# A change to a kernel

A Trainium2 kernel in raw Bass. Each change is traced through the code before it is run; then its result is given, and at the end why.

## The inputs

From the reference program:

~~~python
D_MODEL = 1024
BATCH = 1
SEQ = 512
DEPTH = 1
CHUNK = 64
POOL_WINDOWS = (2, 4, 8, 16)
POOL_GROUPS = len(POOL_WINDOWS)
D_POOL = D_MODEL // 2
POOL_GC = D_POOL // POOL_GROUPS
RWKV_HEAD = 64
D_RWKV = D_MODEL
RWKV_HEADS = D_RWKV // RWKV_HEAD
D_DECAY_LORA = 64
D_AAA_LORA = 64
D_GATE_LORA = 160
D_FF = 4 * D_MODEL
N_BRANCH = 2
D_SHIFTED = 3 * D_RWKV + D_DECAY_LORA + D_AAA_LORA + D_GATE_LORA
D_IN = D_POOL + D_SHIFTED + N_BRANCH * D_MODEL
SHIFT_SPLITS = (D_RWKV, 2 * D_RWKV, 3 * D_RWKV, 3 * D_RWKV + D_DECAY_LORA,
                3 * D_RWKV + D_DECAY_LORA + D_AAA_LORA)
ALPHA = (2 * DEPTH) ** 0.25
BETA = (8 * DEPTH) ** -0.25
LN_EPS = 1e-5
GN_EPS = 64e-5
kernel_name = "hybrid_pool_rwkv7_adaln_deepnorm"
_drawn_inputs = setup_inputs
def setup_inputs(seed: int = 0) -> dict:
    key = jax.random.key(seed)
    ks = jax.random.split(key, 28)
    L = DEPTH
    def nrm(k, shape, scale):
        return jax.random.normal(k, shape, jnp.float32) * scale
    return {
        "x": nrm(ks[0], (BATCH, SEQ, D_MODEL), 1.0),
        "c": nrm(ks[1], (BATCH, D_MODEL), 1.0),
        "w_ada": nrm(ks[2], (L, D_MODEL, 6 * D_MODEL), 0.5 * D_MODEL ** -0.5),
        "b_ada": nrm(ks[3], (L, 6 * D_MODEL), 0.02),
        "w_in": nrm(ks[4], (L, D_MODEL, D_IN), D_MODEL ** -0.5),
        "mu_shift": jax.random.uniform(ks[5], (L, D_SHIFTED), jnp.float32),
        "pool_mix": nrm(ks[6], (L, POOL_GROUPS, POOL_GC, POOL_GC), POOL_GC ** -0.5),
        "pool_scale": 1.0 + nrm(ks[7], (L, D_POOL), 0.1),
        "w_pool_up": nrm(ks[8], (L, D_POOL, D_MODEL), D_POOL ** -0.5),
        "w0": jax.random.uniform(ks[9], (L, D_RWKV), jnp.float32, -4.0, 1.0),
        "w_decay_up": nrm(ks[10], (L, D_DECAY_LORA, D_RWKV), 0.5 * D_DECAY_LORA ** -0.5),
        "a0": nrm(ks[11], (L, D_RWKV), 0.5),
        "w_aaa_up": nrm(ks[12], (L, D_AAA_LORA, D_RWKV), 0.5 * D_AAA_LORA ** -0.5),
        "w_gate_up": nrm(ks[13], (L, D_GATE_LORA, D_RWKV), D_GATE_LORA ** -0.5),
        "k_k": 0.85 + nrm(ks[14], (L, D_RWKV), 0.05),
        "k_a": 1.0 + nrm(ks[15], (L, D_RWKV), 0.05),
        "r_k": nrm(ks[16], (L, RWKV_HEADS, RWKV_HEAD), 0.1),
        "gn_g": 1.0 + nrm(ks[17], (L, D_RWKV), 0.05),
        "gn_b": nrm(ks[18], (L, D_RWKV), 0.02),
        "w_rwkv_up": nrm(ks[19], (L, D_RWKV, D_MODEL), D_RWKV ** -0.5),
        "w_out": nrm(ks[20], (L, D_MODEL, D_MODEL), BETA * D_MODEL ** -0.5),
        "ln1_g": 1.0 + nrm(ks[21], (L, D_MODEL), 0.05),
        "ln1_b": nrm(ks[22], (L, D_MODEL), 0.02),
        "w_ff1": nrm(ks[23], (L, D_MODEL, D_FF), D_MODEL ** -0.5),
        "w_ff2": nrm(ks[24], (L, D_FF, D_MODEL), BETA * D_FF ** -0.5),
        "ln2_g": 1.0 + nrm(ks[25], (L, D_MODEL), 0.05),
        "ln2_b": nrm(ks[26], (L, D_MODEL), 0.02),
    }
def setup_inputs(seed=0):
    import zlib
    import numpy as np
    out = dict(_drawn_inputs(seed))
    spreads = {}
    factors = {'w_decay_up': 5.059,
     'k_k': 8.0,
     'k_a': 5.424,
     'gn_g': 7.825,
     'gn_b': 28.394,
     'ln1_b': 2.713,
     'ln2_b': 2.806,
     'pool_scale': 3.348}
    for name, (base, spread) in spreads.items():
        noise = np.random.default_rng([zlib.crc32(name.encode()), seed]).standard_normal(out[name].shape)
        drawn = base * np.exp(spread * noise) if base else spread * noise
        out[name] = __import__('jax').numpy.asarray(drawn.astype(out[name].dtype))
    for name, factor in factors.items():
        out[name] = (out[name] * factor).astype(out[name].dtype)
    return out
~~~

## The kernel

This version passes the check below. Parts that the changes do not touch are left out, as marked.

~~~python
import itertools
from contextlib import ExitStack
import concourse.bass as bass
from concourse import mybir
P = 128
ALU = mybir.AluOpType
ACT = mybir.ActivationFunctionType
AX_X = mybir.AxisListType.X
F32 = mybir.dt.float32
F32R = mybir.dt.float32r
def build(nc, x, c, w_ada, b_ada, w_in, mu_shift, pool_mix, pool_scale, w_pool_up, w0, w_decay_up, a0,
          w_aaa_up, w_gate_up, k_k, k_a, r_k, gn_g, gn_b, w_rwkv_up, w_out, ln1_g, ln1_b, w_ff1, w_ff2,
          ln2_g, ln2_b, out):
    S, D = x.shape[1], x.shape[2]
    KT = D // P
    TB = S // P
    H = r_k.shape[1]
    N = r_k.shape[2]
    PAIRS = H * N // P
    C = 64
# ... lines 21 to 36 left out
    with ctx:
# ... lines 38 to 43 left out
        def sem(name):
            if name not in sems:
                sems[name] = ctx.enter_context(nc.semaphore(name))
            return sems[name]
        xrows, res = same_place(("xrows", [P, TB, D], F32), ("res", [P, KT, S], F32))
# ... lines 49 to 51 left out
        h2_hi, = same_place(("h2_hi", [P, KT, S], F32R))
        y = sb("y", [P, KT, S])
        RING = 2
        w_raw = [sb(f"w_raw{s}", [P, KT, P]) for s in range(RING)]
        w_hi = [sb(f"w_hi{s}", [P, KT, P], F32R) for s in range(RING)]
        w_lo = [sb(f"w_lo{s}", [P, KT, P], F32R) for s in range(RING)]
# ... lines 58 to 72 left out
        ident = sb("ident", [P, P])
# ... lines 74 to 82 left out
        mod = sb("mod", [P, 48])
# ... lines 84 to 112 left out
        h2_lo, = same_place(("h2_lo", [P, KT, S], F32R))
# ... lines 114 to 128 left out
        mix_hi, mix_lo = sb("mix_hi", [P, KT, S], F32R), sb("mix_lo", [P, KT, S], F32R)
        small = sb("small", [P, 64])
        stat = sb("stat", [P, 2 * TB, 6])
        b_low = [ctx.enter_context(nc.psum_tensor(f"bank{b}", [P, 512], F32)) for b in range(2)]
        pset = [ctx.enter_context(nc.psum_tensor(f"set{s}", [P, 2, 512], F32)) for s in range(3)]
        bank = [b_low[0][:, :], b_low[1][:, :]] + [pset[b // 2][:, b % 2, :] for b in range(6)]
# ... lines 135 to 140 left out
        def h2_f32(f):
            return (t2[:, :], t3[:, :], left[:, 0, :], left[:, 1, :])[f % 4]
# ... lines 143 to 155 left out
        def by_half(t, rows=slice(0, P)):
            return Q[rows, t * BPT:(t + 1) * BPT, :].rearrange("p (h g c) v -> p g h (c v)", h=2, g=2)
        def one_g(t, g, rows=slice(0, P)):
# ... lines 159 to 201 left out
        def wait_set_free(eng, name, it):
# ... lines 203 to 216 left out
            elif prev == "mod":
# ... lines 218 to 249 left out
        K_UP = len(srcs)
# ... lines 251 to 260 left out
            plan((K_RU, K_PU), n, ups(n))
        K_OUT = len(srcs)
        NOUT = KT
        srcs += [None] * NOUT
        K_FF = len(srcs)
        DFF = w_ff1.shape[2]
        NU = DFF // (4 * P)
# ... lines 268 to 274 stand in the diff
        def slot_of(k):
            if k < K_UP:
                return k % 2
            if k < K_FF:
                return (2, 0, 1)[(k - K_UP) % 3]
            return SLOT[k - K_FF]
        ring_raws = itertools.cycle((0, 1, 2))
        def raw_slot_of(k):
            if k < K_UP:
                return k % 2
            if srcs[k] is not None:
                return next(ring_raws) if k < K_FF else CHUNK_RAW[k - K_FF]
            return 3 + (k - K_OUT) % 3 if k < K_FF else FORM_RAW[FORMS[k - K_FORM]]
        raw_of = [raw_slot_of(k) for k in range(len(srcs))]
        before, seen = [], {}
        for k in range(len(srcs)):
            before.append(seen.get(slot_of(k)))
            seen[slot_of(k)] = k
# ... lines 293 to 334 left out
        for g, at in enumerate(((2, 3), (4, 5, 7), (8, 9, 10, 11), (12, 13, 14, 15, 16))):
# ... lines 336 to 338 left out
        def col(idx, rows=P):
            return params[0:rows, idx:idx + 1]
        def der(idx, rows=P):
            return derived[0:rows, idx:idx + 1]
# ... lines 343 to 347 left out
        def part_of(k, buf):
            return cut_to(k, buf[slot_of(k)])
        def two_by(tile):
            return tile[:, :, :].rearrange("p k n -> p (k n)").rearrange("p (i f) -> p i f", i=2)
        def load_chunk(sp, k):
            if raw_before[k] is not None:
                sp.wait_ge(sem("lo_ready"), raw_before[k] + 1)
            if raw_of[k] == 7:
                sp.wait_ge(sem("w_used"), K_PU[KT - 1] + 1)
            sp.dma_start(raw_part(k), srcs[k]).then_inc(sem(f"w_in{raw_of[k]}"), 16)
        LAST_FORM = dict(B11="T2", B12="T3", B21="T4", B22="B22")
        def load_out(sp, o):
            z, at = o // 4, o % 4
            if o >= 3:
                sp.wait_ge(sem("lo_ready"), K_OUT + o - 3 + 1)
            src = w_out[0, 2 * P * at:2 * P * (at + 1), z * S:(z + 1) * S].rearrange("(i p) f -> p i f", p=P)
            sp.dma_start(two_by(w_raw[3 + o % 3]), src).then_inc(sem(f"w_in{3 + o % 3}"), 16)
        def load_quarter(sp, u, name):
# ... lines 366 to 370 left out
            elif name == "B22":
                sp.wait_ge(sem("w_used"), K_PU[KT - 1] + 1)
            else:
                sp.wait_ge(sem("lo_ready"), K_OUT + {"B11": 6, "B12": 7, "B21": 5}[name] + 1)
            src = w_ff2[0, (4 * u + 2 * i) * P:(4 * u + 2 * i + 2) * P, z * S:(z + 1) * S].rearrange("(i p) f -> p i f", p=P)
            sp.dma_start(two_by(w_raw[raw]), src).then_inc(sem(f"w_in{raw}"), 16)
# ... lines 377 to 381 left out
        OUT_BANKS = ((4, 5, 0, 1), (2, 3, 6, 7))
# ... lines 383 to 385 left out
        def lup_next(sp, n):
            for q in range(2):
                if n >= 1:
                    wait_made(sp, f"lora{q}", n - 2)
                cols = slice((2 * n + q) * P, (2 * n + q + 1) * P)
                sp.dma_start(lup[0:DW, q, 0, :], w_decay_up[0, :, cols]).then_inc(sem("lup_in"), 16)
                sp.dma_start(lup[DW:P, q, 0, :], w_aaa_up[0, :, cols]).then_inc(sem("lup_in"), 16)
        def gup_next(sp, n):
            if n >= 1:
                wait_made(sp, "gate", n)
            for q in range(2):
                cols = slice((2 * n + q) * P, (2 * n + q + 1) * P)
# ... lines 398 to 403 stand in the diff
            if m in LO_BY_DVE and (unit or m > 3):
                eng.wait_ge(sem("lo_by_dve"), units * 5 + (5 * unit + m - 3))
            elif unit == 0 and m < 4:
                eng.wait_ge(sem("lo_ready"), K_FF + m + 1)
            elif m < 4:
                eng.wait_ge(sem("lo_ready"), units * 6 + (K_FF + 4 + 6 * (unit - 1) + 4 + m + 1))
            else:
                eng.wait_ge(sem("lo_ready"), units * 6 + (K_FF + 4 + 6 * unit + m - 7 + 1))
        def loop_link(eng, counts, q, per, step):
            base, seen = {name: counts.get(name, 0) for name in per}, {}
            def link(ins, name=None):
                name = name or step
                seen[name] = seen.get(name, 0) + 1
                ins.then_inc(sem(name), 1)
                eng.wait_ge(sem(name), q * per[name] + (base[name] + seen[name]))
# ... lines 419 to 423 left out
        def _(sp):
            def prow(ap):
                return ap.rearrange("o (r f) -> (o r) f", f=P)
            rows = [(0, rows1["b_ada"], prow(b_ada)), (0, rows1["mu"], prow(mu_shift[:, 0:26 * P])), (0, rows1["w0"], prow(w0)),
# ... lines 428 to 432 left out
            for q in range(2 * KT):
# ... lines 434 to 438 left out
                if 2 <= q < 2 + len(rows):
                    tab, at, src = rows[q - 2]
                    sp.dma_start(ptab[at:at + src.shape[0], tab, 0:src.shape[1]], src).then_inc(sem("params_in"), 16)
                sp.dma_start(ada[q % NADA][:, :], w_ada[0, kt * P:(kt + 1) * P, sec * D:(sec + 1) * D]).then_inc(sem(f"ada_in{q % NADA}"), 16)
                if q == KT - 1:
                    for j in range(TB):
                        sp.dma_start(xtok[:, j, :], x[0, j * P:(j + 1) * P, :]).then_inc(sem("x_in"), 16)
            for tab, at, src in rows[2 * KT - 2:]:
# ... lines 447 to 451 left out
            for k in range(RING, K_UP):
# ... lines 453 to 458 left out
            for k in (K_UP, K_UP + 1):
# ... lines 460 to 495 left out
            sp.wait_ge(sem("stored"), 16 * TB)
        @block.gpsimd
        def _(pool):
            counts = {}
            def link(ins, name=None):
                key = name or "pool_step"
                counts[key] = counts.get(key, 0) + 1
                ins.then_inc(sem(key), 1)
                pool.wait_ge(sem(key), counts[key])
# ... lines 505 to 524 left out
            for z in range(2):
                half = slice(z * C, (z + 1) * C)
# ... lines 527 to 541 left out
            def split_lo(k):
                pool.wait_ge(sem("hi_ready"), k + 1)
                link(pool.tensor_tensor(part_of(k, w_lo), raw_part(k), part_of(k, w_hi).bitcast(F32), ALU.subtract), "lo_ready")
            for k in range(2):
                split_lo(k)
            for f in range(1, KT, 2):
                pool.wait_ge(sem("h_f32"), f + 1)
                pool.wait_ge(sem("h_hi_ready"), f + 1)
                link(pool.tensor_tensor(h_lo[:, f, :], hf[f % 4][:, :], h_hi[:, f, :].bitcast(F32), ALU.subtract), "h_lo_by_pool")
            pool.wait_ge(sem("h_lo_by_dve"), KT // 2)
            for k in range(2, 5):
                split_lo(k)
            def over_tokens(dc):
                return dc[:, :, :, :].rearrange("p h g c -> p (h g c)").unsqueeze(2).to_broadcast([P, 16, C])
            def y_low(m):
                pool.wait_ge(sem("y_hi_ready"), m + 1)
                link(pool.tensor_tensor(y_lo[:, m, :], y[:, m, :], y_hi[:, m, :].bitcast(F32), ALU.subtract), "y_lo_ready")
            def slot(it, s):
# ... lines 560 to 573 left out
                if it == QUADS and s in (2, 5):
                    for m in range(s - 2, s + 1):
                        y_low(m)
                if splitting(it, s) is not None:
                    split_lo(splitting(it, s))
            for it in range(-1, QUADS + 1):
                for s in range(SLOTS):
# ... lines 581 to 594 stand in the diff
                pool.wait_ge(sem("hi_ready"), K_FF + m + 1)
                link(pool.tensor_tensor(w_lo[SLOT[m]][:, :, :], w_raw[FORM_RAW[FORMS[m - 4]]][:, :, :], w_hi[SLOT[m]][:, :, :].bitcast(F32),
                                        ALU.subtract), "lo_ready")
            with pool.Fori(0, NU - 1) as q:
                again = loop_link(pool, counts, q, {"lo_ready": 6}, "pool_step")
                for m in (0, 1, 7, 8, 9, 10):
                    pool.wait_ge(sem("hi_ready"), q * PER + (K_FF + PER + m + 1))
                    raw = w_raw[CHUNK_RAW[m] if m < 4 else FORM_RAW[FORMS[m - 4]]]
                    again(pool.tensor_tensor(w_lo[SLOT[m]][:, :, :], raw[:, :, :], w_hi[SLOT[m]][:, :, :].bitcast(F32), ALU.subtract), "lo_ready")
# ... lines 604 to 608 left out
        def _(act):
            counts = {}
            def link(ins, name=None):
                key = name or "act_step"
                counts[key] = counts.get(key, 0) + 1
                ins.then_inc(sem(key), 1)
                act.wait_ge(sem(key), counts[key])
            def split_hi(k):
                if K_OUT <= k < K_FF:
                    act.wait_ge(sem("scaled"), k - K_OUT + 1)
# ... lines 619 to 626 left out
                if before[k] is not None:
                    act.wait_ge(sem("w_used"), before[k] + 1)
                link(act.activation(part_of(k, w_hi), raw_part(k), ACT.Copy), "hi_ready")
                assert counts["hi_ready"] == k + 1
            def shift_first(k, dst, mucol, rows=P):
                act.wait_ge(sem("w_used"), k + 1)
                link(act.activation(dst, in_bank(k)[0:rows, :], ACT.Copy, scale=der(OMM + mucol, rows)), "kept")
            act.dma_start(crow[:, :], c.rearrange("o (r f) -> (o r) f", f=P)).then_inc(sem("c_in"), 16)
            act.wait_ge(sem("c_cols"), 1)
            link(act.activation(derived[:, CS:CS + KT], derived[:, CCOL:CCOL + KT], ACT.Tanh, scale=0.5), "c_tanh")
            for k in range(2):
                split_hi(k)
            for f in range(KT):
                act.wait_ge(sem("h_f32"), f + 1)
                link(act.activation(h_hi[:, f, :], hf[f % 4][:, :], ACT.Copy), "h_hi_ready")
            for k, (dst, mucol, rows) in enumerate(((xwa, 24, P), (xg0, 25, P), (xg1, 26, DG1))):
                shift_first(k, dst[0:rows, :], mucol, rows)
# ... lines 644 to 647 left out
                else:
                    link(act.activation(dst[0:rows, :], dst[0:rows, :], ACT.Tanh, scale=0.5), "lora_act")
            def keep(tile, name, it):
                wait_made(act, name, it)
                link(act.activation(by_half(tile), psum_flat(set_of(name)), ACT.Copy), "act_kept")
# ... lines 653 to 709 left out
            def gate_tanh(n, m):
                k = (K_GP, K_GR)[m][n]
                act.wait_ge(sem("w_used"), k + 1)
# ... lines 713 to 726 left out
            def slot(it, s):
# ... lines 728 to 740 left out
                elif k is not None and k < K_GATE:
                    g = k - NCHUNK
                    act.wait_ge(sem("w_used"), k + 1)
# ... lines 744 to 804 left out
                if tail and s == 13:
# ... lines 806 to 808 left out
                    for q in range(2):
                        m = 2 * (it - 1) + q
                        link(act.activation(y[:, m, :], pset[set_of("yT")][:, q, :], ACT.Identity, scale=col(rows1["gn_g"] + m),
                                            bias=col(P + rows2["gn_b"] + m)), "y_turned")
# ... lines 813 to 840 left out
            def pool_scaled(g):
# ... lines 842 to 844 left out
                link(act.activation(lnv[:, :], bank[4 + g % 2], ACT.Copy, scale=col(P + 8 + g)), "pool_scaled")
                link(act.activation(mp_hi[:, g, :], lnv[:, :], ACT.Copy), "mp_hi_ready")
            def high_raw(link, n):
                i = n % 2
                if n % 4 < 2:
                    link(act.activation(a_hi[:, 0, i, :], left[:, i, 0:S // 2], ACT.Copy), "a_hi")
                else:
                    link(act.activation(a_hi[:, 2:4, i, :], halves(right(n)), ACT.Copy), "a_hi")
            def high_sums(link, n, units=0):
                i = n % 2
                act.wait_ge(sem("a_summed"), units * 4 + (n + 1))
                if n % 4 < 2:
                    link(act.activation(a_hi[:, 1, i, :], a_sum[:, 0, :], ACT.Copy), "a_hi")
                else:
                    link(act.activation(a_hi[:, 4:7, i, :], a_sum[:, 1:4, :], ACT.Copy), "a_hi")
            def mixed_hi(n):
                act.wait_ge(sem("mix_sum"), n + 1)
                link(act.activation(mix_hi[:, n, :], f1[:, :], ACT.Copy), "mixed_hi")
            for m in (PAIRS - 2, PAIRS - 1):
                y_high(m)
            split_hi(K_UP)
# ... lines 866 to 869 left out
            split_hi(K_UP + 1)
            for g in range(2, GP):
                pool_scaled(g)
            split_hi(K_UP + 2)
# ... lines 874 to 876 left out
            for n in range(1, KT):
# ... lines 878 to 882 left out
                if n + 3 == KT - 1:
                    for j in range(TB):
                        act.dma_start(xrows[:, j, :], x[0, j * P:(j + 1) * P, :]).then_inc(sem("x_again"), 16)
                split_hi(K_RU[n] + 3)
                if n == KT - 3:
                    act.wait_ge(sem("x_again"), 16 * TB)
                    for j in range(TB):
                        link(act.activation(xrows[:, j, :], xrows[:, j, :], ACT.Copy, scale=ALPHA), "rows_ready")
                split_hi(K_PU[n] + 3)
                mixed_hi(n)
            link(act.activation(small[:, 57:58], ones_col[:, :], ACT.Copy, scale=LN_EPS))
            link(act.activation(small[:, 56:57], ones_col[:, :], ACT.Sqrt))
            for o in range(3, NOUT):
                split_hi(K_OUT + o)
            for m in range(2):
                split_hi(K_FF + m)
            def root(g, stage):
                act.wait_ge(sem("ln_spread"), 2 * stage + g + 1)
                variances = small[:, 20 + 4 * g:24 + 4 * g].rearrange("p (j two) -> p j two", two=2)[:, :, 1]
                link(act.activation(small[:, 32 + 2 * g:34 + 2 * g], variances, ACT.Sqrt, bias=small[:, 57:58]), "ln_std")
# ... lines 903 to 917 stand in the diff
                act.wait_ge(sem("w_used"), q * PER + (base * PER + K_FF + m + 1))
                link(act.activation(f2[:, :], bank[m][:, :], ACT.Relu), "relu")
                if base:
                    act.wait_ge(sem("a_low"), q * 8 + 8 * base)
                link(act.activation(left[:, m, :] if m < 2 else right(m), f2[:, :], ACT.Square), "hidden_raw")
            for m in range(4):
# ... lines 924 to 927 left out
            for m in range(8, PER):
                split_hi(K_FF + m)
            def split_again(link, m, q, base):
                if m < 4:
                    act.wait_ge(sem(f"w_in{CHUNK_RAW[m]}"), q * 16 + 16 * (uses[K_FF + m] + base))
# ... lines 933 to 938 left out
                act.wait_ge(sem("w_used"), q * PER + (base * PER + K_FF + BEFORE[m] + 1))
                raw = w_raw[CHUNK_RAW[m] if m < 4 else FORM_RAW[FORMS[m - 4]]]
                link(act.activation(w_hi[SLOT[m]][:, :, :], raw[:, :, :], ACT.Copy), "hi_ready")
# ... lines 942 to 956 left out
            def out_tokens(at):
                half, z, first = BACK[at]
                act.wait_ge(sem("turned_back"), at + 1)
                for row in range(2):
                    link(act.activation(xt2[:, 2 * half + row, z * S:(z + 1) * S], bank[first + row], ACT.Copy), "out_tokens")
# ... lines 962 to 965 left out
            link(act.activation(xt2[:, 0, :], xt2[:, 0, :], ACT.Identity, scale=small[:, 36:37], bias=small[:, 40:41]), "first_normed")
            root(1, 1)
        @block.vector
        def _(dve):
            counts = {}
            def link(ins, name=None):
                key = name or "dve_step"
                counts[key] = counts.get(key, 0) + 1
                ins.then_inc(sem(key), 1)
                dve.wait_ge(sem(key), counts[key])
            dve.wait_ge(sem("c_turned"), 1)
            link(dve.tensor_copy(derived[:, CCOL:CCOL + KT], bank[0][:, 2 * P:2 * P + KT]), "c_cols")
# ... lines 978 to 1112 left out
            def slot(it, s):
# ... lines 1114 to 1138 left out
                if s == 2 and tail:
                    cols = slice(8 + 8 * it, 16 + 8 * it)
                    wait_made(dve, "mod", it)
                    link(dve.tensor_tensor(mod[:, cols], pset[set_of("mod")][:, 0, 0:KT], params[:, cols], ALU.add), "mod2")
# ... lines 1143 to 1303 left out
            def low_tile(link, m, unit, units=0):
                dve.wait_ge(sem("hi_ready"), units * PER + (K_FF + PER * unit + m + 1))
# ... lines 1306 to 1327 left out
            def scaled_tile(raw, z, row):
                row = row[:, z * S:(z + 1) * S].unsqueeze(1).to_broadcast([P, 2, S])
                link(dve.tensor_tensor(two_by(w_raw[raw]), two_by(w_raw[raw]), row, ALU.mult), "scaled")
            def part(j, z):
                return xrows[:, j, z * S:(z + 1) * S]
            def wait_half(unit, place, row, units=0):
                if row == 0:
                    dve.wait_ge(sem("half_made"), units * NFORM + (NFORM * unit + place + 1))
                else:
                    dve.wait_ge(sem("w_used"), units * PER + (K_FORM + unit * PER + place + 1))
            def take(link, unit, at, row, units=0, sequence=PLAIN):
                wait_half(unit, sequence.index(at), row, units)
                half, z = READ_INTO[at][0] // 2, READ_INTO[at][1]
                tokens = slice(half * S // 2, (half + 1) * S // 2)
                for b in range(2):
                    f = 4 * z + 2 * row + b
                    product = bank[PRODUCTS[at][1] + row][:, b * S // 2:(b + 1) * S // 2]
                    link(dve.scalar_tensor_tensor(out=res[:, f, tokens], in0=product, scalar=mod[:, 40 + f:41 + f], in1=res[:, f, tokens],
# ... lines 1346 to 1348 left out
            mv = small[:, 20:28].rearrange("p (j two) -> p j two", two=2)
            def spreads(g):
                for j in (2 * g, 2 * g + 1):
                    link(dve.bn_aggr(small[:, 20 + 2 * j:22 + 2 * j], stat[:, 2 * j:2 * j + 2, :]), "ln_spread" if j % 2 else None)
            def columns(g, stage):
                dve.wait_ge(sem("ln_std"), 2 * stage + g + 1)
                link(dve.reciprocal(small[:, 36 + 2 * g:38 + 2 * g], small[:, 32 + 2 * g:34 + 2 * g]))
                link(dve.scalar_tensor_tensor(out=small[:, 40 + 2 * g:42 + 2 * g], in0=mv[:, 2 * g:2 * g + 2, 0], scalar=-1.0,
                                              in1=small[:, 36 + 2 * g:38 + 2 * g], op0=ALU.mult, op1=ALU.mult), "ln_cols")
# ... lines 1358 to 1360 left out
            def take_out(j, z):
                if j < TB - 1:
                    dve.wait_ge(sem("out_made"), (TB - 1) * z + j + 1)
                else:
                    dve.wait_ge(sem("w_used"), K_OUT + 4 * z + 4)
                link(dve.tensor_tensor(part(j, z), bank[OUT_BANKS[z][j]], part(j, z), ALU.add), "out_taken")
                statistics(j, z)
            for n in range(KT):
                gate = G[:, 2 * (n % 4):2 * (n % 4) + 2, :]
                dve.wait_ge(sem("gated"), 2 * n + 2)
                dve.wait_ge(sem("w_used"), K_RU[n] + 1)
                link(dve.scalar_tensor_tensor(out=f2[:, :], in0=gate[:, 1, :], scalar=1.0, in1=bank[2 + n % 2], op0=ALU.add, op1=ALU.mult), "ru_taken")
                dve.wait_ge(sem("w_used"), K_PU[n] + 1)
                link(dve.scalar_tensor_tensor(out=f1[:, :], in0=gate[:, 0, :], scalar=1.0, in1=bank[6 + n % 2], op0=ALU.add, op1=ALU.mult), "pu_taken")
                link(dve.tensor_tensor(f1[:, :], f1[:, :], f2[:, :], ALU.add), "mix_sum")
                dve.wait_ge(sem("mixed_hi"), n + 1)
                link(dve.tensor_tensor(mix_lo[:, n, :], f1[:, :], mix_hi[:, n, :].bitcast(F32), ALU.subtract), "mixed")
                if n == 0:
                    dve.wait_ge(sem("gate_row"), 1)
                if 2 <= n <= 4:
                    scaled_out(n - 2)
            for o in range(3, NOUT):
                scaled_out(o)
            dve.wait_ge(sem("rows_ready"), TB)
            for j in range(TB):
# ... lines 1386 to 1408 stand in the diff
                        take(link, unit, at, row, units)
            for m in range(4):
                dve.wait_ge(sem("hidden_raw"), m + 1)
# ... lines 1412 to 1418 stand in the diff
                if m == 1:
                    summed(link, "T2", 0)
                    low_tile(link, 5, 0)
                if m == 2:
                    low_tile(link, 6, 0)
            takes(link, 0)
# ... lines 1425 to 1449 left out
            def turned_statistics(at):
                half, z, first = BACK[at]
                for row in range(2):
# ... lines 1453 to 1457 left out
                    link(dve.bn_stats(stat[:, 2 * j + z, :], bank[first + row] if half else xt2[:, j, z * S:(z + 1) * S]))
            def gain(j):
                mean = small[:, 20 + 2 * j:21 + 2 * j]
                if j < 2:
                    link(dve.scalar_tensor_tensor(out=xt2[:, j, :], in0=xt2[:, j, :], scalar=mean, in1=ln_rows[:, 0, :],
                                                  op0=ALU.subtract, op1=ALU.mult))
                    return
                for half, z, first in BACK[2:]:
                    columns_of = slice(z * S, (z + 1) * S)
                    link(dve.scalar_tensor_tensor(out=xt2[:, j, columns_of], in0=bank[first + j % 2], scalar=mean, in1=ln_rows[:, 0, columns_of],
                                                  op0=ALU.subtract, op1=ALU.mult))
            def shift(j):
                link(dve.scalar_tensor_tensor(out=xt2[:, j, :], in0=xt2[:, j, :], scalar=small[:, 36 + j:37 + j], in1=ln_rows[:, 1, :],
# ... lines 1471 to 1497 left out
        def _(pe):
            pe.wait_ge(sem("ident_ready"), 1)
            pe.wait_ge(sem("c_in"), 16)
            pe.transpose(bank[0][:, 2 * P:2 * P + KT], crow[:, :], ident[0:KT, 0:KT]).then_inc(sem("c_turned"), 1)
# ... lines 1502 to 1507 left out
            pe.wait_ge(sem("x_in"), 16 * TB)
# ... lines 1509 to 1524 left out
            def terms_of(k, m):
                kt, term = m // 3, m % 3
                w, hx = ((w_hi, h_hi), (w_hi, h_lo), (w_lo, h_hi))[term]
                width = srcs[k].shape[2]
                return in_bank(k)[0:width, :], w[slot_of(k)][:, kt, 0:width], hx[:, kt, :]
            for k in range(5):
                pe.wait_ge(sem("lo_ready"), k + 1)
# ... lines 1532 to 1535 left out
                for m in range(3 * KT):
                    if m % 3 == 0:
                        pe.wait_ge(sem(("h_lo_by_dve", "h_lo_by_pool")[m // 3 % 2]), m // 6 + 1)
                    o, w, hx = terms_of(k, m)
                    mm = pe.matmul(o, w, hx, start=(m == 0), stop=(m == 3 * KT - 1))
                mm.then_inc(sem("w_used"), 1)
            pieces_done = [0]
            def gemm_piece():
                k, part = 5 + pieces_done[0] // 6, pieces_done[0] % 6
                pieces_done[0] += 1
                if part == 0:
                    pe.wait_ge(sem("lo_ready"), k + 1)
# ... lines 1548 to 1553 left out
                for m in range(4 * part, 4 * part + 4):
                    o, w, hx = terms_of(k, m)
                    mm = pe.matmul(o, w, hx, start=(m == 0), stop=(m == 3 * KT - 1))
                if part == 5:
                    mm.then_inc(sem("w_used"), 1)
# ... lines 1559 to 1598 left out
            def both_to_pairs(name, it, left, x, z):
                wait_set_free(pe, name, it)
                ps, h = pset[set_of(name)], int(name[2])
                for c in range(HC):
                    for p in range(2):
                        for q in range(2):
                            rows = slice(N * p, N * p + N)
# ... lines 1606 to 1608 left out
            def both_to_heads(name, it, left, x, z):
                wait_set_free(pe, name, it)
                ps, h = pset[set_of(name)], int(name[2])
                for c in range(HC):
                    for p in range(2):
                        for q in range(2):
                            rows = slice(C * q, C * q + C)
# ... lines 1616 to 1655 left out
            def modulation(it):
                pe.wait_ge(sem("ada2_used"), KT * it)
                wait_set_free(pe, "mod", it)
# ... lines 1659 to 1684 left out
            def slot(it, s):
# ... lines 1686 to 1791 left out
                if s == 19 and work:
                    wait_kept(pe, "TB", it)
# ... lines 1794 to 1815 left out
            def product(k, o, hi, lo, free, ready=None, more=0):
                kts = srcs[k].shape[1]
                pe.wait_ge(sem("lo_ready"), more + (k + 1))
# ... lines 1819 to 1825 left out
                mm.then_inc(sem("w_used"), 1)
# ... lines 1827 to 1834 left out
            def pool_up(n):
                product(K_PU[n], bank[6 + n % 2], mp_hi, mp_lo, taken("pu_taken", n - 1),
                        (lambda kt: pe.wait_ge(sem("mp_ready"), kt + 1)) if n == 0 else None)
            def mix_pool(g):
# ... lines 1839 to 1841 left out
                pe.matmul(bank[4 + g % 2], wmix[:, g, :], UP[g][:, :], start=True, stop=True).then_inc(sem("pool_mixed"), 1)
# ... lines 1843 to 1847 left out
            def turn_back(at):
                half, z, first = BACK[at]
                for row in range(2):
                    j = 2 * half + row
                    for f in range(4):
                        mm = pe.transpose(bank[first + row][:, f * P:(f + 1) * P], res[:, 4 * z + f, j * P:(j + 1) * P], ident[:, :])
# ... lines 1854 to 1856 left out
            def quarters(unit, free, units=0, last=False):
                sequence = LAST if last else PLAIN
                for place, at in enumerate(sequence):
                    form, first = PRODUCTS[at]
                    wait_low(pe, 4 + at, unit, units)
                    w = [two_by(half[SLOT[4 + at]]) for half in (w_hi, w_lo)]
                    for row in range(2):
# ... lines 1864 to 1867 left out
                        for b in range(2):
                            to = bank[first + row][:, b * S // 2:(b + 1) * S // 2]
                            columns = slice((2 * row + b) * P, (2 * row + b + 1) * P)
                            for i in range(2):
                                if row == 0 and b == 0:
                                    pe.wait_ge(sem("a_low"), units * 8 + (8 * unit + A_READY[form][i]))
                                for m, (a, wx) in enumerate(((a_hi, w[0]), (a_lo, w[0]), (a_hi, w[1]))):
                                    mm = pe.matmul(to, wx[:, i, columns], a[:, form, i, :],
                                                   start=OPENS[at] and b == 0 and i == 0 and m == 0, stop=i == 1 and m == 2, skip_group_check=True)
# ... lines 1877 to 1885 left out
                    mm.then_inc(sem("w_used"), 1)
                    if last and place == 3:
                        taken_through(unit, 1, units)
                        turn_back(0)
                if last:
                    taken_through(unit, 6, units)
                    turn_back(3)
            for n in range(KT):
                if 1 <= n <= KT - 4:
                    out_gates(n + 3, 0)
# ... lines 1896 to 1902 stand in the diff
                    pe.wait_ge(sem(("pool_scaled", "ru_taken")[z]), (GP, KT)[z])
                    pe.wait_ge(sem(("gated", "pu_taken")[z]), (2 * KT, KT)[z])
# ... lines 1905 to 1952 stand in the diff
                for kt in range(KT):
                    for at, (w, hx) in enumerate(((w_hi, h2_hi), (w_hi, h2_lo), (w_lo, h2_hi))):
                        mm = pe.matmul(bank[m][:, :], w[slot][:, kt, :], hx[:, kt, :], start=(kt == 0 and at == 0),
# ... lines 1956 to 1961 stand in the diff
                    if unit and at in (0, 3):
                        pe.wait_ge(sem("taken"), units * (2 * NFORM) + (2 * NFORM * (unit - 1) + 2 * (6, 0, 0, 5)[at] + row + 1))
# ... lines 1964 to 1971 stand in the diff
                    if m < 2:
                        pe.wait_ge(sem("taken"), q * (2 * NFORM) + (2 + m + 1))
                    else:
                        pe.wait_ge(sem("relu"), q * 4 + (m + 1))
                    hidden_chunk(m, q, 1)
                quarters(1, ff_free(1, q, 1), q, last)
            with pe.Fori(0, NU - 2) as q:
# ... lines 1979 to 1984 left out
def kernel(**inputs):
# ... lines 1986 to 1995 left out
    for i, (shape, dtype) in enumerate(_OUTS):
# ... lines 1997 to 2002 left out
~~~

## The check

Each version is built for the chip and then run in the instruction-level simulator with its race detector on. The run must end, and the outputs must be finite and agree with the reference within bounds. A version can fail by a data race, a semaphore race, a deadlock, NaN or inf, wrong values, a read of memory that it has not written, or a refusal by the build. The simulator fills memory that was never written with NaN and refuses most reads of bytes that still belong to an earlier tile.

## Change 1, to the kernel above

~~~diff
--- before.py
+++ after.py
@@ -268,7 +268,7 @@
         PER = 4 + NFORM
         K_FORM = K_FF + 4
         srcs += [w_cols(w_ff1, m * P) for m in range(4)] + [None] * NFORM
-        SLOT = (2, 0, 1, 3, 2, 0, 1, 3, 2, 0, 1)
+        SLOT = (1, 3, 2, 0, 1, 3, 2, 0, 1, 3, 2)
         BEFORE = (8 - PER, 9 - PER, 10 - PER, 7 - PER, 0, 1, 2, 3, 4, 5, 6)
         CHUNK_RAW = (0, 1, 2, 7)
         OUT_USES = {3: 3, 4: 3, 5: 2, 6: 0}
@@ -398,6 +398,12 @@
                 sp.dma_start(lup[:, q, 1, :], w_gate_up[0, 0:P, cols]).then_inc(sem("gup_in"), 16)
                 sp.dma_start(lup[0:DG1, q, 2, :], w_gate_up[0, P:DG, cols]).then_inc(sem("gup_in"), 16)
         LO_BY_DVE = (2, 3, 4, 5, 6)
+        H = S // 2
+        TURN = ((4, 4, 5, 5, 2, 2, 3, 3), (6, 6, 7, 7, 4, 4, 5, 5))
+        def turned(g, f):
+            return bank[TURN[g][f]][:, f % 2 * H:(f % 2 + 1) * H]
+        def side(g):
+            return slice(g * H, (g + 1) * H)
         BACK = ((0, 0, 2), (0, 1, 0), (1, 1, 2), (1, 0, 6))
         PLAIN, LAST = (0, 1, 2, 3, 4, 5, 6), (0, 1, 2, 3, 5, 4, 6)
         def wait_low(eng, m, unit, units=0):
@@ -581,14 +587,13 @@
                     slot(it, s)
             for m in (PAIRS - 2, PAIRS - 1):
                 y_low(m)
-            for k in range(K_UP, K_FF + 1):
+            for k in range(K_UP, K_FF + 2):
                 split_lo(k)
-            pool.wait_ge(sem("last_x_hat"), 1)
-            split_lo(K_FF + 1)
-            for f in range(1, KT, 2):
-                pool.wait_ge(sem("h2_f32"), f + 1)
-                pool.wait_ge(sem("h2_hi"), f + 1)
-                link(pool.tensor_tensor(h2_lo[:, f, :], h2_f32(f), h2_hi[:, f, :].bitcast(F32), ALU.subtract), "h2_lo_by_pool")
+            for g in range(2):
+                for f in range(1, KT, 2):
+                    pool.wait_ge(sem("h2_f32"), g * KT + f + 1)
+                    pool.wait_ge(sem("h2_hi"), g * KT + f + 1)
+                    link(pool.tensor_tensor(h2_lo[:, f, side(g)], h2_f32(f)[:, side(g)], h2_hi[:, f, side(g)].bitcast(F32), ALU.subtract), "h2_lo_by_pool")
             for k in (K_FF + 2, K_FF + 3):
                 split_lo(k)
             for m in range(7, PER):
@@ -903,15 +908,32 @@
             def normalise(j):
                 act.wait_ge(sem("ln_cols"), j // 2 + 1)
                 link(act.activation(xrows[:, j, :], xrows[:, j, :], ACT.Identity, scale=small[:, 36 + j:37 + j], bias=small[:, 40 + j:41 + j]), "x_hat")
+            def row_high(g, f):
+                act.wait_ge(sem("h2_f32"), g * KT + f + 1)
+                link(act.activation(h2_hi[:, f, side(g)], h2_f32(f)[:, side(g)], ACT.Copy), "h2_hi")
+            def residual(g, f):
+                act.wait_ge(sem("h2_f32"), g * KT + f // 2 * 2 + 2)
+                link(act.activation(res[:, f, side(g)], turned(g, f), ACT.Identity, scale=small[:, f:f + 1], bias=small[:, 8 + f:9 + f]), "res_ready")
             root(0, 0)
             normalise(0)
-            normalise(1)
+            for f in range(2):
+                row_high(0, f)
             root(1, 0)
+            for f in range(2, 4):
+                row_high(0, f)
             normalise(2)
+            for f in range(4, KT):
+                row_high(0, f)
+            for f in range(4):
+                residual(0, f)
+            for f in range(4):
+                row_high(1, f)
+            for f in range(4, KT):
+                residual(0, f)
+            for f in range(4, KT):
+                row_high(1, f)
             for f in range(KT):
-                act.wait_ge(sem("h2_f32"), f + 1)
-                link(act.activation(h2_hi[:, f, :], h2_f32(f), ACT.Copy), "h2_hi")
-                link(act.activation(res[:, f, :], bank[4 + f % 4], ACT.Identity, scale=small[:, f:f + 1], bias=small[:, 8 + f:9 + f]), "res_ready")
+                residual(1, f)
             for m in range(2, 4):
                 split_hi(K_FF + m)
             def relu_of(link, m, q, base):
@@ -1386,23 +1408,37 @@
                 take_out(j, 0)
             for name in ("T1", "T3"):
                 summed(link, name, 0)
+            def x_hat(j):
+                link(dve.tensor_scalar(xrows[:, j, :], xrows[:, j, :], small[:, 20 + 2 * j:21 + 2 * j], small[:, 36 + j:37 + j],
+                                       ALU.subtract, ALU.mult), "x_hat_by_dve")
+            def modulated(g, f):
+                dve.wait_ge(sem("x_turned2"), g * KT + f // 2 * 2 + 2)
+                if f >= 4:
+                    dve.wait_ge(sem("h2_lo_by_pool"), g * (KT // 2) + f // 2 - 1)
+                link(dve.tensor_scalar(h2_f32(f)[:, side(g)], turned(g, f), mod[:, 32 + f:33 + f], mod[:, 24 + f:25 + f], ALU.mult, ALU.add), "h2_f32")
+            def row_low(g, f):
+                dve.wait_ge(sem("h2_hi"), g * KT + f + 1)
+                link(dve.tensor_tensor(h2_lo[:, f, side(g)], h2_f32(f)[:, side(g)], h2_hi[:, f, side(g)].bitcast(F32), ALU.subtract), "h2_lo_by_dve")
             take_out(0, 1)
             take_out(1, 1)
             spreads(0)
             take_out(2, 1)
             columns(0, 0)
+            x_hat(1)
+            modulated(0, 0)
+            modulated(0, 1)
             take_out(3, 1)
+            row_low(0, 0)
             spreads(1)
+            modulated(0, 2)
+            modulated(0, 3)
             columns(1, 0)
-            link(dve.tensor_scalar(xrows[:, 3, :], xrows[:, 3, :], small[:, 26:27], small[:, 39:40], ALU.subtract, ALU.mult), "last_x_hat")
-            for f in range(KT):
-                dve.wait_ge(sem("x_turned2"), f + 1)
-                if f >= 4:
-                    dve.wait_ge(sem("h2_lo_by_pool"), f // 2 - 1)
-                link(dve.tensor_scalar(h2_f32(f), bank[(4, 5, 6, 7)[f % 4]], mod[:, 32 + f:33 + f], mod[:, 24 + f:25 + f], ALU.mult, ALU.add), "h2_f32")
-                if f % 2 == 1:
-                    dve.wait_ge(sem("h2_hi"), f)
-                    link(dve.tensor_tensor(h2_lo[:, f - 1, :], h2_f32(f - 1), h2_hi[:, f - 1, :].bitcast(F32), ALU.subtract), "h2_lo_by_dve")
+            x_hat(3)
+            row_low(0, 2)
+            for g, f in ((0, 4), (0, 6), (1, 0), (1, 2), (1, 4), (1, 6)):
+                modulated(g, f)
+                modulated(g, f + 1)
+                row_low(g, f)
             def takes(link, unit, units=0):
                 for at in range(1, NFORM):
                     for row in range(2):
@@ -1412,7 +1448,7 @@
                 if m < 3:
                     lows(link, m)
                 else:
-                    dve.wait_ge(sem("res_ready"), KT)
+                    dve.wait_ge(sem("res_ready"), 2 * KT)
                     last_lows(link, m, 0)
                 if m == 0:
                     low_tile(link, 4, 0)
@@ -1896,7 +1932,18 @@
                     out_gates(n + 3, 1)
                 rwkv_up(n)
                 pool_up(n)
-            for o in range(NOUT):
+            def out_rows(o, rows):
+                z, at = o // 4, o % 4
+                wh, wl = two_by(w_hi[slot_of(K_OUT + o)]), two_by(w_lo[slot_of(K_OUT + o)])
+                for j in rows:
+                    for i in range(2):
+                        for m, (a, w) in enumerate(((mix_hi, wh), (mix_lo, wh), (mix_hi, wl))):
+                            mm = pe.matmul(bank[OUT_BANKS[z][j]], a[:, 2 * at + i, j * P:(j + 1) * P], w[:, i, :],
+                                           start=at == 0 and i == 0 and m == 0, stop=at == 3 and i == 1 and m == 2)
+                    if at == 3 and j < TB - 1:
+                        mm.then_inc(sem("out_made"), 1)
+                return mm
+            for o in range(NOUT - 2):
                 z, at = o // 4, o % 4
                 k = K_OUT + o
                 if at == 0:
@@ -1905,48 +1952,47 @@
                 pe.wait_ge(sem("lo_ready"), k + 1)
                 if z == 0:
                     pe.wait_ge(sem("mixed"), 2 * at + 2)
-                wh, wl = two_by(w_hi[slot_of(k)]), two_by(w_lo[slot_of(k)])
-                for j in range(TB):
-                    for i in range(2):
-                        for m, (a, w) in enumerate(((mix_hi, wh), (mix_lo, wh), (mix_hi, wl))):
-                            mm = pe.matmul(bank[OUT_BANKS[z][j]], a[:, 2 * at + i, j * P:(j + 1) * P], w[:, i, :],
-                                           start=at == 0 and i == 0 and m == 0, stop=at == 3 and i == 1 and m == 2)
-                    if at == 3 and j < TB - 1:
-                        mm.then_inc(sem("out_made"), 1)
-                mm.then_inc(sem("w_used"), 1)
-            def turn(f, j):
-                return pe.transpose(bank[(4, 5, 6, 7)[f % 4]][:, j * P:(j + 1) * P], xrows[:, j, f * P:(f + 1) * P], ident[:, :])
+                out_rows(o, range(TB)).then_inc(sem("w_used"), 1)
+            for g in range(2):
+                for o in (NOUT - 2, NOUT - 1):
+                    if g == 0:
+                        pe.wait_ge(sem("lo_ready"), K_OUT + o + 1)
+                    mm = out_rows(o, (2 * g, 2 * g + 1))
+                    if g == 1:
+                        mm.then_inc(sem("w_used"), 1)
+            def turn(g, f):
+                for j in (2 * g, 2 * g + 1):
+                    mm = pe.transpose(turned(g, f)[:, (j - 2 * g) * P:(j - 2 * g + 1) * P], xrows[:, j, f * P:(f + 1) * P], ident[:, :])
+                mm.then_inc(sem("x_turned2"), 1)
             pe.wait_ge(sem("out_taken"), TB)
-            pe.wait_ge(sem("x_hat"), 2)
-            for f in range(2):
-                turn(f, 0)
-                turn(f, 1)
-            pe.wait_ge(sem("x_hat"), 3)
-            turn(0, 2)
-            turn(1, 2)
-            pe.wait_ge(sem("last_x_hat"), 1)
-            turn(0, 3).then_inc(sem("x_turned2"), 1)
-            turn(1, 3).then_inc(sem("x_turned2"), 1)
-            for f in range(2, 4):
-                for j in range(TB):
-                    mm = turn(f, j)
-                mm.then_inc(sem("x_turned2"), 1)
-            for kt in range(KT):
-                pe.wait_ge(sem(("h2_lo_by_dve", "h2_lo_by_pool")[kt % 2]), kt // 2 + 1)
-                if kt < 4:
-                    pe.wait_ge(sem("res_ready"), kt + 1)
-                    for j in range(TB):
-                        mm = turn(kt + 4, j)
-                    mm.then_inc(sem("x_turned2"), 1)
-                for n in range(2):
-                    k = K_FF + n
-                    if kt == 0:
-                        pe.wait_ge(sem("lo_ready"), k + 1)
-                    for m, (w, hx) in enumerate(((w_hi, h2_hi), (w_hi, h2_lo), (w_lo, h2_hi))):
-                        mm = pe.matmul(bank[n][:, :], w[slot_of(k)][:, kt, :], hx[:, kt, :], start=(kt == 0 and m == 0),
-                                       stop=(kt == KT - 1 and m == 2))
-                    if kt == KT - 1:
-                        mm.then_inc(sem("w_used"), 1)
+            pe.wait_ge(sem("x_hat_by_dve"), 1)
+            pe.wait_ge(sem("x_hat"), 1)
+            for f in range(KT):
+                if f == 4:
+                    pe.wait_ge(sem("out_taken"), TB + 2)
+                turn(0, f)
+            for g in range(2):
+                for kt in range(KT):
+                    pe.wait_ge(sem(("h2_lo_by_dve", "h2_lo_by_pool")[kt % 2]), g * (KT // 2) + kt // 2 + 1)
+                    for n in range(2):
+                        k = K_FF + n
+                        if g == 0 and kt == 0:
+                            pe.wait_ge(sem("lo_ready"), k + 1)
+                        for m, (w, hx) in enumerate(((w_hi, h2_hi), (w_hi, h2_lo), (w_lo, h2_hi))):
+                            mm = pe.matmul(bank[n][:, side(g)], w[slot_of(k)][:, kt, :], hx[:, kt, side(g)],
+                                           start=g == 0 and kt == 0 and m == 0, stop=kt == KT - 1 and m == 2, skip_group_check=True)
+                        if g == 1 and kt == KT - 1:
+                            mm.then_inc(sem("w_used"), 1)
+                    if g == 0 and kt == 5:
+                        pe.wait_ge(sem("out_taken"), 2 * TB)
+                        pe.wait_ge(sem("x_hat_by_dve"), 2)
+                        pe.wait_ge(sem("x_hat"), 2)
+                        for f in range(4):
+                            turn(1, f)
+                    if g == 0 and kt == KT - 1:
+                        for f in range(4, KT):
+                            pe.wait_ge(sem("res_ready"), (2, 4)[f // 6])
+                            turn(1, f)
             def hidden_chunk(m, units, base):
                 slot = SLOT[m]
                 wait_low(pe, m, base, units)
@@ -1956,6 +2002,7 @@
                                        stop=(kt == KT - 1 and at == 2))
                 mm.then_inc(sem("w_used"), 1)
             for m in (2, 3):
+                pe.wait_ge(sem("res_ready"), (6, 8)[m - 2])
                 hidden_chunk(m, 0, 0)
             def ff_free(unit, units, base):
                 def free(at, row):
@@ -1964,8 +2011,8 @@
                     elif at == 1:
                         pe.wait_ge(sem("relu"), units * 4 + (4 * base + row + 1))
                 return free
-            pe.wait_ge(sem("h2_f32"), KT)
-            pe.wait_ge(sem("res_ready"), KT)
+            pe.wait_ge(sem("h2_f32"), 2 * KT)
+            pe.wait_ge(sem("res_ready"), 2 * KT)
             quarters(0, ff_free(0, 0, 0))
             def next_unit(q, last=False):
                 for m in range(4):
~~~

### Trace

1. Hunks in order.
- `SLOT` becomes (1, 3, 2, 0, ...): which `w_hi`/`w_lo` slot each FF chunk and form uses.
- New helpers: `H = S // 2` (256), `TURN`, `turned`, `side`.
- Pool: splits through K_FF+1 without the `last_x_hat` wait; odd `h2_lo` rows are made per token half g.
- ACT: `row_high` and `residual` per half, interleaved with `root` and `normalise(0)`, `normalise(2)`.
- DVE: `x_hat(1)`, `x_hat(3)`, `modulated`, `row_low`; `res_ready` target 2*KT.
- PE: the last two out chunks are cut by rows; `turn(g, f)` uses half banks; banks 0 and 1 accumulate by half; new `res_ready` waits before chunks 2 and 3; doubled final waits.

2. Slots. `BEFORE` says m=0 follows m=8, 1 follows 9, 2 follows 10, 3 follows 7, and m≥4 follows m-4. New `SLOT`: [0]=[8]=1, [1]=[9]=3, [2]=[10]=2, [3]=[7]=0, [4]=[0]=1, [5]=[1]=3. All agree. In the first unit, `before` is derived from `slot_of`, so `split_hi` waits `w_used` for the true earlier holder. The planning lines up to K_OUT are partly left out. Whichever out chunk held slot 1, its `w_used` needs no FF result, so no cycle arises.

3. Slot 3 is now filled first by K_FF+1, earlier than before. Could its memory still belong to something else? Its allocation is left out. ACT reaches this split after `split_hi(K_OUT + 7)`, whose three-slot cycle waited for out chunk 4, so every up product is complete. Raw 7's own wait stands at `K_PU[KT - 1] + 1`, also earlier. No printed line shows a later user.

4. `H` rebinds the head count (16) to 256. `PAIRS = H * N // P` is evaluated earlier and keeps 8. Closures traced afterwards would see 256. The printed block bodies use `S // 2`, `N`, `C` and `HC`; no printed line after the rebinding means heads. Left-out lines cannot be checked.

5. Out rows. o=0..5 run whole. Then g=0 does o=6, 7 on rows 0, 1 (banks 2, 3), and g=1 rows 2, 3 (banks 6, 7). `start` is only at at=0, so these accumulate. `out_made` for z=1 rises to 4 and 5 (rows 0, 1) and 6 (row 2), in `take_out`'s order. Row 3 waits `w_used` K_OUT+8, incremented on o=7's last row; o=6 gives K_OUT+7 before it. That matmul has no `out_made`, so no instruction carries both. The weights of both chunks stay held until g=1 finishes, which is when `w_used` says so.

6. Do `xrows` and `res` overlap, since `same_place` names both? Its definition is left out. In the removed order `turn(5, 0)` waited `res_ready` 2 and then read `xrows[:, 0, 640:768]`; a byte-for-byte overlay would already have lost that to `res[:, 1, :]`. The earlier version passed with this forced order, so no such overlay exists, and the new half writes to `res` do not hit `xrows` that way.

7. Bank reuse for the turns. g=0 puts f=0..3 in banks 4, 5 (`out_taken` 4: z=0 rows 0, 1 were read) and f=4..7 in banks 2, 3 (`out_taken` TB+2=6: z=1 rows 0, 1 were read). g=1 puts f=0..3 in 6, 7 after `out_taken` 8. It puts f=4, 5 in bank 4 after `res_ready` 2, and f=6, 7 in bank 5 after 4, since (2, 4)[f // 6] gives 2, 2, 4, 4. Residuals (0,0)..(0,3) are counts 1 to 4.
Chunk 2 overwrites bank 2 after 6 (residuals (0,4), (0,5)), chunk 3 bank 3 after 8. `quarters` waits for all 16.

8. Two engines in one bank. The Trainium skill's PSUM page says any two of PE, ACT and DVE in one bank and quadrant collide, even at disjoint columns. `modulated` waits `x_turned2` at `f // 2 * 2 + 2`, so for f=0 both halves of bank 4 are turned. `residual` waits the same pair count on `h2_f32`, so DVE has finished both halves before ACT reads. The last trip, (1,6), waits 16 in both. No overlap.

9. Banks 0, 1 by halves. The only `start` is g=0, kt=0, m=0. The skill's PSUM page says it clears written-bits over the whole 2 KiB bank, and a matmul without it overwrites where the bit is clear. Columns 256:512 first receive g=1, kt=0, m=0 and are overwritten; later terms add. Banks 0 and 1 receive no transposes meanwhile. `skip_group_check=True` covers the early stop, a form `quarters` also uses. Fp32 half rows fit one bank.

10. Staging buffers. `h2_f32(4)` reuses t2's side 0. Its readers are ACT `row_high(0, 0)` and DVE `row_low(0, 0)`, which waited `h2_hi` 1. f=5 reuses f=1's, read by Pool: the wait is `h2_lo_by_pool` 1, and Pool itself had waited `h2_hi` 2. f=6 follows `row_low(0, 2)`, f=7 waits pool 2. For g=1, f<4 uses the other columns; f=4 waits pool 5, f=6 waits 6. Those are Pool's fifth and sixth rows. Later ACT writes to `left` follow `w_used`, which follows all `h2_lo` rows.

11. Counters. DVE emits `h2_f32` in (g, f) order; ACT emits `row_high` in (g, f) order even with residuals between, so `h2_hi` equals g*8+f+1. `h2_lo_by_dve` and `h2_lo_by_pool` run 1..4 then 5..8, matching `g * (KT // 2) + kt // 2 + 1`. PE reads `h2_hi` behind those same waits. `x_hat` is 1, 2 for rows 0, 2; `x_hat_by_dve` 1, 2 for rows 1, 3. `x_hat(3)` uses small 26 and 39, as the removed line did; `x_hat(1)` uses 22 and 37, row 1's mean and reciprocal. The printed `last_x_hat` waits and increment all go.

12. Deadlock walk. DVE `columns(0, 0)` needs `root(0, 0)`, which needs `spreads(0)`: done. PE turns need `normalise(0)` and `x_hat(1)`: available. DVE `row_low(0, 0)` needs `row_high(0, 0)`; ACT stops at `root(1, 0)` for `spreads(1)`, which follows that row_low. DVE `columns(1, 0)` gets its root; `row_low(0, 2)` gets `row_high(0, 2)` after it. `normalise(2)` follows.
Middle: `modulated(1, 0)` needs `x_turned2` 10, given after PE kt=5, which needs Pool's third row and so `h2_hi` 6: ACT supplies it before its residuals.
Late: `modulated(1, 4)` needs 14, given after kt=7 and `res_ready` 2; ACT gives residuals (0,0)..(0,3) before `row_high(1, 0)`. Pool's fifth row needs `h2_hi` 10, which `modulated(1, 1)` allows. Residuals (0,4)..(0,7) need only `h2_f32` 8. ACT then finishes rows and residuals, and chunk splits 2 and 3 follow. No cycle.

13. DVE's later `take` writes `res` after `res_ready` 16. Operands are legal: DVE and ACT read fp32 PSUM, Pool touches only SBUF.

14. Weighing: every new count, bank and buffer closes. The riskiest access is `turn(1, 4)` into bank 4 while halves are being drained, closed by `pe.wait_ge(sem("res_ready"), (2, 4)[f // 6])`. Residual doubt lies in unseen uses of `H` and slot 3's memory. The forecast is a pass.

Verdict before the run: it passes the check (chance of passing: 83 in 100).

### Result

The version passed the check. It also gave the right result on a Trainium2 chip.

## Why change 1 passed

A near version failed with a data race:

~~~text
PsumBankConflict: PSUM bank conflict (core 0): DVE READ(set1) and the earlier PE WRITE(set1) both use PSUM bank 4, partitions 0-31, and nothing orders them: the earlier instruction is PE instruction #5507 and engine DVE is only synchronized with PE instructions through #5505.
Prior Instruction I-10802 :  PE Matmult out=[dt.float32@set1_set+384:[[1024, 128], [1, 128]]] in=[dt.float32@ident_set:[[128, 128], [1, 128]], dt.float32@xrows_set+1152:[[4096, 128], [1, 128]]] start_tensor_calc=True stop_tensor_calc=True is_transpose=True tile_size=(128, 128) tile_position=(0, 0)  update:S[x_turned2]++1
[cut]
~~~

From that version to this one:

~~~diff
--- before.py
+++ after.py
@@ -1413,5 +1413,5 @@
                                        ALU.subtract, ALU.mult), "x_hat_by_dve")
             def modulated(g, f):
-                dve.wait_ge(sem("x_turned2"), g * KT + f + 1)
+                dve.wait_ge(sem("x_turned2"), g * KT + f // 2 * 2 + 2)
                 if f >= 4:
                     dve.wait_ge(sem("h2_lo_by_pool"), g * (KT // 2) + f // 2 - 1)
~~~

The change packs two feature tiles into one bank: `TURN[0]` is `(4, 4, 5, 5, 2, 2, 3, 3)`, so `turn(0, 0)` and `turn(0, 1)` fill the two column halves of bank 4. The deciding rule, from the message and the Trainium skill's PSUM page, is that two engines collide by bank and quadrant even at disjoint columns.

The near version waited `g * KT + f + 1`. Its message names a PE transpose to `set1_set+384` from `xrows_set+1152`: row j=1 (1024) plus 128, so f=1, the second transpose of `turn(0, 1)`. DVE was synchronized only through #5505, and the writer was #5507. The unnamed DVE read is likely `modulated(0, 0)`, released at count 1 while PE was filling the other half.

Now `g * KT + f // 2 * 2 + 2` asks for 2, so both halves are written before DVE reads either. `residual` applies the same pairing to `h2_f32`, keeping ACT out until DVE has left the bank. The g=1 refills of banks 4 and 5 wait on `res_ready` 2 or 4, and those of banks 6 and 7 on `out_taken` 8. Before the change each f had a whole bank among 4 to 7, and tiles 4 to 7 waited on `res_ready`, so `f + 1` sufficed there.

The trace in hindsight. The forecast was right. Step 8 decided it: it applied the bank-and-quadrant rule to shared half banks and closed it with the pair wait `f // 2 * 2 + 2`, checked for f=0 and recounted as 16 for (1,6). Step 14 ranked `turn(1, 4)` as riskiest, while the near version broke at the wait of step 8. Steps 3 and 4 rested on left-out lines, the allocation of slot 3 and unseen uses of `H`; step 6 inferred the placement of `xrows` and `res` from the earlier version's pass. The simulator pass shows no fault from these there, and the chip run gave the right result.

To carry over. When a change packs two tiles into the same quadrants of one PSUM bank, recount every producer wait per bank rather than per tile: the reading engine must wait until the writing engine has finished all its pieces there, or the writing engine must wait for that read before it writes its next piece.
